# A change to a kernel

A Trainium2 kernel in Tile for eight cores. Each change is traced through the code before it is run; then its result is given, and at the end why.

## The inputs

From the reference program:

~~~python
D_MODEL = 2048
BATCH = 1
SEQ = 256
DEPTH = 1
D_CONV = 512
N_CONV_GROUPS = 4
D_ATT = 1024
N_HEADS = 8
HEAD_DIM = 128
D_CFM = 512
N_CFM_GROUPS = 4
D_MIX = D_CONV + D_ATT + D_CFM
D_IN = 3 * D_CONV + 3 * D_ATT + 2 * D_CFM
SHORT_CONV_W = 3
CFM_CONV_W = 31
MOBA_BLOCK = 256
MOBA_TOPK = 3
Q_CHUNK = 64
N_GROUPS = 4
EXPERTS_PER_GROUP = 8
N_EXPERTS = N_GROUPS * EXPERTS_PER_GROUP
TOPK_IN_GROUP = 2
D_EXPERT = 512
ROW_BLOCK = 128
EPS = 1e-6
NEG = -1e30
kernel_name = 'hymba_parallel_conv_moba_conformer_hmoe'
_drawn_inputs = setup_float32
def setup_float32(seed: int = 0) -> dict:
    key = jax.random.key(0)
    ks = jax.random.split(key, 20)
    L, D = DEPTH, D_MODEL
    def nrm(k, shape, scale):
        return jax.random.normal(k, shape, jnp.float32) * scale
    return {
        'x': nrm(ks[0], (BATCH, SEQ, D), 1.0),
        'norm1_g': 1.0 + nrm(ks[1], (L, D), 0.01),
        'w_in': nrm(ks[2], (L, D, D_IN), D ** -0.5),
        'conv_a_w': nrm(ks[3], (L, SHORT_CONV_W, D_CONV), SHORT_CONV_W ** -0.5),
        'conv_c_w': nrm(ks[4], (L, CFM_CONV_W, D_CFM), CFM_CONV_W ** -0.5),
        'conv_c_b': nrm(ks[5], (L, D_CFM), 0.01),
        'ln_c_g': 1.0 + nrm(ks[6], (L, D_CFM), 0.01),
        'ln_c_b': nrm(ks[7], (L, D_CFM), 0.01),
        'w_out': nrm(ks[8], (L, D_MIX, D), D_MIX ** -0.5),
        'norm2_g': 1.0 + nrm(ks[9], (L, D), 0.01),
        'router_g_w': nrm(ks[10], (L, D, N_GROUPS), D ** -0.5),
        'router_g_b': nrm(ks[11], (L, N_GROUPS), 0.01),
        'router_e_w': nrm(ks[12], (L, D, N_EXPERTS), D ** -0.5),
        'router_e_b': nrm(ks[13], (L, N_EXPERTS), 0.01),
        'w_gate': nrm(ks[14], (L, N_EXPERTS, D, D_EXPERT), D ** -0.5),
        'w_up': nrm(ks[15], (L, N_EXPERTS, D, D_EXPERT), D ** -0.5),
        'w_down': nrm(ks[16], (L, N_EXPERTS, D_EXPERT, D), D_EXPERT ** -0.5),
        'final_g': 1.0 + nrm(ks[17], (D,), 0.01),
    }
def setup_float32(seed=0):
    import zlib
    import numpy as np
    out = dict(_drawn_inputs(seed))
    spreads = {}
    factors = {'norm1_g': 2.909,
     'conv_c_b': 3.441,
     'ln_c_g': 14.004,
     'ln_c_b': 49.054,
     'norm2_g': 3.218,
     'router_g_b': 8.883,
     'router_e_b': 19.693,
     'final_g': 180.779}
    for name, (base, spread) in spreads.items():
        noise = np.random.default_rng([zlib.crc32(name.encode()), seed]).standard_normal(out[name].shape)
        drawn = base * np.exp(spread * noise) if base else spread * noise
        out[name] = __import__('jax').numpy.asarray(drawn.astype(out[name].dtype))
    for name, factor in factors.items():
        out[name] = (out[name] * factor).astype(out[name].dtype)
    return out
def setup_inputs():
    return {k: jnp.asarray(v).astype(jnp.bfloat16) for k, v in setup_float32(0).items()}
~~~

## The kernel

This version passes the check below. Parts that the changes do not touch are left out, as marked.

~~~python
import ml_dtypes
import numpy as np
import concourse.bass as bass
from concourse import mybir
BF = mybir.dt.bfloat16
F16 = mybir.dt.float16
F32 = mybir.dt.float32
ALU = mybir.AluOpType
ACTF = mybir.ActivationFunctionType
AX = mybir.AxisListType
AXES = ("core_a", "core_b", "hbm")
EPS = 1e-6
C = 64
NE = 4
# ... lines 15 to 22 left out
        "router_g_w": (None, AXES, None),
        "router_e_w": (None, AXES, None),
        "w_gate": (None, AXES, None, None),
        "w_up": (None, AXES, None, None),
        "w_down": (None, AXES, None, None),
    }
def _consts(nc):
    p = np.arange(128)
    ident = (p[:, None] == p[None, :]).astype(np.float32)
    tri = (p[:, None] < p[None, :]).astype(np.float32)
    sel = np.zeros((128, 2, 32), np.float32)
    for c in range(2):
        for a in range(16):
            sel[p % 16 == a, c, c * 16 + a] = 1
    iota = np.broadcast_to(np.arange(C, dtype=np.float32), (128, C))
    tb = np.concatenate([tri, sel.reshape(128, 64), iota], 1).astype(ml_dtypes.bfloat16)
    grp = (p[:, None] % 32 == p[None, :] % 32).astype(np.float32) / 2048
    tf = np.concatenate([ident, grp], 1).astype(np.float32)
    own = np.zeros((8, 128, 2, 32), np.float32)
    for r in range(8):
        for a in range(16):
            for c in range(2):
                own[r, 16 * r + a, c, c * 16 + a] = 1
    own = own.reshape(8 * 128, 64).astype(ml_dtypes.bfloat16)
    slope = np.zeros((8, 128, 1), np.float32)
    for r in range(8):
        slope[r] = 2.0 ** (-(r + 1))
    return (
        nc.inline_tensor(ident.astype(ml_dtypes.bfloat16), name="ktab_i"),
        nc.inline_tensor(tb, name="ktab_b"),
        nc.inline_tensor(tf, name="ktab_f"),
        nc.inline_tensor(own, name="ktab_own"),
        nc.inline_tensor(slope.reshape(1024, 1), name="ktab_slope"),
    )
def kernel(tc, ins, outs):
    nc = tc.nc
    out = outs[0][0]
    tab_i, tab_b, tab_f, tab_own, tab_slope = _consts(nc)
    sy, act, dve, pool_e, pe = nc.sync, nc.scalar, nc.vector, nc.gpsimd, nc.tensor
    stream = []
    def load(out_ap, in_ap, depth=5):
        i = sy.dma_start(out=out_ap, in_=in_ap)
        if len(stream) >= depth:
            tc.add_manual_dep(
                i.ins,
                stream[-depth].ins.name,
                mybir.DependencyInfo(mybir.DependencyClass.Sync, mybir.DependencyReason.DATA),
                reason="stream depth",
            )
        stream.append(i)
    with (
        tc.sbuf_pool(name="const", bufs=1) as cst,
        tc.sbuf_pool(name="wts", bufs=1) as wp,
    ):
        st_lg = cst.tile([128, 2, 37], F32, name="lg")
        xn_all = cst.tile([128, 2, 8, 256], BF, name="xn_all")
        identb = cst.tile([128, 128], BF, name="identb")
        tabb = cst.tile([128, 128 + 64 + C], BF, name="tabb")
        tabf = cst.tile([128, 256], F32, name="tabf")
        own = cst.tile([128, 2, 32], BF, name="own")
        slope = cst.tile([128, 1], F32, name="slope")
        gT2 = cst.tile([128, 16], F32, name="gT2")
# ... lines 85 to 90 stand in the diff
        x_sb = wp.tile([128, 2, 2048], BF, name="x_sb", tag="Xg0")
        xv = ins["x"][0].rearrange("(c p) d -> p c d", p=128)
        for q in range(4):
            load(x_sb[:, :, 512 * q : 512 * q + 512], xv[:, :, 512 * q : 512 * q + 512])
        pid_sp = sy.partition_id()
        pid_act = act.partition_id()
        pid_dve = dve.partition_id()
        pid_pool = pool_e.partition_id()
        epst = cst.tile([128, 1], F32, name="epst")
        act.preload_act_table_set("natural_log_exp_and_others")
        pool_e.memset(epst[:], EPS)
        pool_e.memset(onesb[:], 1.0)
        def rsqrt(dst, src, scale, part=slice(0, 128)):
            act.activation(dst, src, ACTF.Ln, bias=epst[part], scale=scale)
            act.activation(dst, dst, ACTF.Exp, scale=-0.5)
        pool_e.memset(onesf[:], 1.0)
        def load_expert(e, slot):
            gs = ins["w_gate"][0, e].rearrange("(p k) f -> p k f", p=128)
            us = ins["w_up"][0, e].rearrange("(p k) f -> p k f", p=128)
            ds_ = ins["w_down"][0, e].rearrange("(k p) f -> p k f", p=128)
            gt, dt_ = [], []
            for q in range(4):
                g = wp.tile([128, 4, 2, 512], BF, name="wgu", tag=f"{slot}g{q}")
                gt.append(g)
                for s in range(2):
                    k0 = 4 * q + 2 * s
                    load(g[:, 2 * s : 2 * s + 2, 0, :], gs[:, k0 : k0 + 2])
                    load(g[:, 2 * s : 2 * s + 2, 1, :], us[:, k0 : k0 + 2])
            for q in range(4):
                d = wp.tile([128, 4, 512], BF, name="wd", tag=f"{slot}d{q}")
                dt_.append(d)
                for s in range(2):
                    load(d[:, 2 * s : 2 * s + 2], ds_[:, 2 * s : 2 * s + 2, 512 * q : 512 * q + 512])
            return gt, dt_
        with tc.sbuf_pool(name="pa", bufs=1) as pa, tc.psum_pool(name="psa", bufs=8) as psp:
            def bank():
                return psp.tile([128, 512], F32, name="bk", tag="bk")
            def bankb():
                return psp.tile([128, 1024], BF, name="bkb", tag="bk")
            ln_src = pa.tile([1, 512], F32, name="ln_src")
            ln_dst = pa.tile([8, 512], F32, name="ln_dst")
            ac_src = pa.tile([128, 2, 256], BF, name="ac_src")
            ac_dst = pa.tile([128, 8, 2, 256], BF, name="ac_dst")
            yb_src = pa.tile([128, 256], F16, name="yb_src")
            yb_dst = pa.tile([128, 8, 256], F16, name="yb_dst")
            st_src = pa.tile([128, 2, 37], F32, name="st_src")
            st_dst = pa.tile([128, 8, 2, 37], F32, name="st_dst")
            xn_src = pa.tile([128, 2, 256], BF, name="xn_src")
            cc_ctx = tc.collective(
                replica_groups=[list(range(8))],
                shared_outs=[ln_dst[:], ac_dst[:], yb_dst[:], st_dst[:], xn_all[:]],
                sems=5,
            )
            cc = cc_ctx.__enter__()
            s_ln, s_ac, s_yb, s_st, s_xn = cc.sems
            gv = pa.tile([16, 128], BF, name="gv")
            act.dma_start(out=gv[:], in_=ins["norm1_g"][0].rearrange("(k p) -> k p", p=128))
            win = ins["w_in"][0].rearrange("(k p) c -> p k c", p=128)
            w12 = wp.tile([128, 16, 256], BF, name="w12", tag="Xg3")
            wq = wp.tile([128, 16, 128], BF, name="wq", tag="Xd0")
            wk = wp.tile([128, 16, 128], BF, name="wk", tag="Xd1")
            wv = wp.tile([128, 16, 128], BF, name="wv", tag="Xd2")
            wb = wp.tile([128, 16, 64], BF, name="wb", tag="Xd3")
            for dst, off, wid in (
                (w12[:, :, 0:64], 512, 64),
                (w12[:, :, 64:128], 4608, 64),
                (w12[:, :, 128:192], 1024, 64),
                (w12[:, :, 192:256], 5120, 64),
                (wq[:], 1536, 128),
                (wk[:], 2560, 128),
                (wv[:], 3584, 128),
                (wb[:], 0, 64),
            ):
                for h in range(2):
                    load(dst[:, 8 * h : 8 * h + 8], win[:, 8 * h : 8 * h + 8, bass.ds(pid_sp * wid + off, wid)])
            cw = pa.tile([31, 128], BF, name="cw")
            dve.memset(cw[:], 0.0)
            pool_e.dma_start(out=cw[28:31, 0:64], in_=ins["conv_a_w"][0])
            pool_e.dma_start(out=cw[:, 64:128], in_=ins["conv_c_w"][0])
            cvec = pa.tile([128, 3], BF, name="cvec")
            dve.memset(cvec[:], 0.0)
            for i, n in enumerate(("conv_c_b", "ln_c_g", "ln_c_b")):
                pool_e.dma_start(out=cvec[64:128, i : i + 1], in_=ins[n][0].rearrange("(p o) -> p o", o=1))
# ... lines 174 to 179 stand in the diff
            pool_e.dma_start(out=rw[:, :, 4:36], in_=ins["router_e_w"][0].rearrange("(m p) e -> p m e", p=128))
            pool_e.dma_start(out=rbias[:, 0:4], in_=ins["router_g_b"][0:1, :].to_broadcast([128, 4]))
            pool_e.dma_start(out=rbias[:, 4:36], in_=ins["router_e_b"][0:1, :].to_broadcast([128, 32]))
            g2l = pa.tile([128, 18], BF, name="g2l")
            pool_e.dma_start(
                out=g2l[:, 0:2],
                in_=ins["norm2_g"][0, bass.ds(pid_pool * 256, 256)].rearrange("(m p) -> p m", p=128),
# ... lines 187 to 235 stand in the diff
            load(wac[0:64], wo[0:512].rearrange("(r p) c -> p r c", p=64))
# ... lines 237 to 268 stand in the diff
                for k in range(16):
# ... lines 270 to 305 stand in the diff
            var, zc = lw[hp, 0:256], lw[hp, 256:512]
            mean = zz[hp, 256:512]
            act.activation(mean, lsum[hp, 0:256], ACTF.Copy, scale=1.0 / 512)
# ... lines 309 to 381 stand in the diff
            tc.psum_pool(name="psf", bufs=1) as psf,
            tc.psum_pool(name="psb", bufs=7) as psp,
        ):
            def bank():
                return psp.tile([128, 512], F32, name="bk", tag="bk")
            def bankb():
                return psp.tile([128, 1024], BF, name="bkb", tag="bk")
# ... lines 389 to 397 stand in the diff
            for c in range(2):
                dve.scalar_tensor_tensor(lg[:, c, 0:36], lg[:, c, 0:36], rstd2[:, c : c + 1], rbias[:], ALU.mult, ALU.add)
            gm = pb.tile([128, 2, 1], F32, name="gm")
            dve.tensor_reduce(gm[:], lg[:, :, 0:4], AX.X, ALU.max)
            eg = pb.tile([128, 2, 4], F32, name="eg")
            dve.tensor_tensor(eg[:], lg[:, :, 0:4], gm[:].to_broadcast([128, 2, 4]), ALU.subtract)
            pen = pb.tile([128, 2, 4], F32, name="pen")
            dve.tensor_scalar(pen[:], eg[:], 0.0, -1e30, ALU.is_lt, ALU.mult)
            act.activation(eg[:], eg[:], ACTF.Exp)
            le = pb.tile([128, 2, 32], F32, name="le")
            mx8 = pb.tile([128, 2, 8], F32, name="mx8")
            for c in range(2):
                dve.tensor_tensor(
                    le[:, c].rearrange("p (g e) -> p g e", g=4),
                    lg[:, c, 4:36].rearrange("p (g e) -> p g e", g=4),
                    pen[:, c, :, None].to_broadcast([128, 4, 8]),
                    ALU.add,
                )
                dve.max(mx8[:, c], le[:, c])
            lel = pb.tile([128, 2, NE], F32, name="lel")
            dve.tensor_copy(lel[:], le[:, :, bass.ds(pid_dve * NE, NE)])
            m1 = pb.tile([128, 2, NE], F32, name="m1")
            m2 = pb.tile([128, 2, NE], F32, name="m2")
            A = pb.tile([128, 2, NE], F32, name="A")
            Ab = pb.tile([128, 2, NE], BF, name="Ab")
            G = pb.tile([128, 2, NE], F32, name="G")
            bc = [128, 2, NE]
            dve.tensor_tensor(m1[:], lel[:], mx8[:, :, 0:1].to_broadcast(bc), ALU.is_equal)
            dve.tensor_tensor(m2[:], lel[:], mx8[:, :, 1:2].to_broadcast(bc), ALU.is_equal)
            dve.tensor_tensor(m2[:], m2[:], m1[:], ALU.is_gt)
            dve.tensor_tensor(Ab[:], m1[:], m2[:], ALU.add)
            dve.tensor_tensor(A[:], m1[:], m2[:], ALU.add)
            pp = bank()
            pe.matmul(pp[:, 0:NE], tri, Ab[:, 0], start=True, stop=True)
            pe.matmul(pp[:, NE : 2 * NE], onesb[:], Ab[:, 0], start=True, stop=False)
            pe.matmul(pp[:, NE : 2 * NE], tri, Ab[:, 1], start=False, stop=True)
            pos = pb.tile([128, 2, NE], F32, name="pos")
            dve.scalar_tensor_tensor(
                pos[:].rearrange("p c e -> p (c e)"), pp[:, 0 : 2 * NE], 1.0, A[:].rearrange("p c e -> p (c e)"), ALU.add, ALU.mult
            )
            dve.tensor_scalar(pos[:], pos[:], -1.0, None, ALU.add)
            P = pb.tile([128, 2, NE, C], BF, name="P")
# ... lines 440 to 446 stand in the diff
            dve.tensor_tensor(e2[:], mx8[:, :, 1:2], mx8[:, :, 0:1], ALU.subtract)
            act.activation(e2[:], e2[:], ACTF.Exp)
            gg = pb.tile([128, 2, 2], F32, name="gg")
            dve.scalar_tensor_tensor(gg[:, :, 0:1], e2[:], 1.0, pg[:], ALU.add, ALU.mult)
            dve.reciprocal(gg[:, :, 0:1], gg[:, :, 0:1])
            dve.tensor_tensor(gg[:, :, 1:2], gg[:, :, 0:1], e2[:], ALU.mult)
            dve.tensor_tensor(m1[:], m1[:], gg[:, :, 0:1].to_broadcast(bc), ALU.mult)
            dve.tensor_tensor(m2[:], m2[:], gg[:, :, 1:2].to_broadcast(bc), ALU.mult)
            dve.tensor_tensor(G[:], m1[:], m2[:], ALU.add)
            h2T = pb.tile([128, 16, NE, C], BF, name="h2T")
            xnf = xn_all[:].rearrange("p c r f -> p c (r f)")
            for k in range(16):
                hp_ = bank()
                for c in range(2):
                    pe.matmul(hp_[:, 0 : NE * C], xnf[:, c, bass.DynSlice(k, 128, step=16)], P[:, c].rearrange("p e s -> p (e s)"), start=(c == 0), stop=(c == 1))
                dst = h2T[:, k].rearrange("p e s -> p (e s)")
                if k % 2:
                    act.activation(dst, hp_[:, 0 : NE * C], ACTF.Copy, scale=gT2[:, k : k + 1])
                else:
                    dve.tensor_scalar(dst, hp_[:, 0 : NE * C], gT2[:, k : k + 1], None, ALU.mult)
            for c in range(2):
                for e in range(NE):
                    dve.tensor_scalar(GPd[:, c, e], iota[:, None, :].to_broadcast([128, 2, C]), pos[:, c, e : e + 1], G[:, c, e : e + 1], ALU.is_equal, ALU.mult)
            gpt = pb.tile([128, NE, 256], BF, name="gpt")
            gps2 = bankb()
            for e in range(NE):
                for c in range(2):
                    pe.transpose(gps2[:, e * 256 + c * 128 : e * 256 + c * 128 + 128], GPd[:, c, e].rearrange("p u s -> p (u s)"), identb[:])
            act.copy(gpt[:].rearrange("p e t -> p (e t)"), gps2[:])
            y_sb = pb.tile([128, NE, 4, 256], BF, name="y_sb")
            def gate_up(e):
                wgt, _ = experts[e]
                gu = bank()
                for k in range(16):
                    for h in range(2):
                        pe.matmul(
                            gu[64 * h : 64 * h + 64, :],
                            h2T[:, k, e],
                            wgt[k // 4][:, k % 4, :, 256 * h : 256 * h + 256],
                            start=(k == 0),
# ... lines 487 to 496 stand in the diff
                for fi in range(2):
                    pe.transpose(ht[:, 128 * fi : 128 * fi + 128], hb[:, 128 * fi : 128 * fi + 128], identb[:])
                hT = pb.tile([128, 2, 2, C], BF, name="hT")
                dve.tensor_copy(hT[:].rearrange("p a b s -> p (a b s)"), ht[:, 0:256])
                return hT
            def down(e, q, hT, dst, i, width=256):
                _, wdt_ = experts[e]
                yp = bank()
                for f in range(4):
                    h, fi = f // 2, f % 2
                    for dh in range(2):
                        pe.matmul(yp[64 * dh : 64 * dh + 64, 0:256], hT[:, fi, h], wdt_[q][:, f, 256 * dh : 256 * dh + 256], start=(f == 0), stop=(f == 3))
                if i % 2:
                    act.copy(dst, yp[:, 0:256])
                else:
                    dve.tensor_copy(dst, yp[:, 0:256])
            for e in range(3):
                hT = gate_up(e)
                for q in range(4):
                    down(e, q, hT, y_sb[:, e, q], q)
            rs_dst = wp.tile([128, 4, 2, 512], BF, name="rs_dst", tag="Bg0")
            rs_src = wp.tile([128, 4, 2, 512], BF, name="rs_src", tag="Bg1")
            fall = wp.tile([128, 8, 512], BF, name="fall", tag="Bg2")
            fo = pb.tile([128, 512], BF, name="fo")
            def scatter(q, banks, es, last):
                for e in es:
                    for c in range(2):
                        for dh in range(2):
                            hs = slice(64 * dh, 64 * dh + 64)
                            pe.matmul(
                                banks[dh][:, 256 * c : 256 * c + 256],
                                gpt[hs, e, 128 * c : 128 * c + 128],
                                y_sb[hs, e, q],
                                start=(e == 0 and c == 0),
                                stop=last,
                                skip_group_check=True,
                            )
            with tc.collective(
                replica_groups=[list(range(8))],
                shared_outs=[rs_dst[:], fall[:]],
                sems=5,
            ) as cc:
                fin = psf.tile([128, 512], F32, name="fin")
                for j in range(4):
                    js = slice(32 * j, 32 * j + 32)
                    for c in range(2):
                        pe.matmul(fin[js, :], own[:, c], xnf[:, c, 512 * j : 512 * j + 512], start=(c == 0), stop=False, tile_position=(0, 32 * j))
                acc = {}
                for q in range(2):
                    acc[q] = [bank(), bank()]
                    scatter(q, acc[q], range(3), False)
                hT = gate_up(3)
                for q in range(4):
                    if q + 1 < 4 and q >= 1:
                        acc[q + 1] = [bank(), bank()]
                        scatter(q + 1, acc[q + 1], range(3), False)
                    down(3, q, hT, y_sb[:, 3, q], 0)
                    scatter(q, acc[q], (3,), True)
                    act.copy(rs_src[:, q, :, 0:256], acc[q][0][:].rearrange("p (c f) -> p c f", c=2))
                    dve.tensor_copy(rs_src[:, q, :, 256:512], acc[q][1][:].rearrange("p (c f) -> p c f", c=2))
                    n = cc.remote_dma_broadcast_einops(
                        rs_dst[:, q], rs_src[:, q], remote_sem=cc.sems[q], rearrange="R (S a) c f -> S (R a) c f", sizes={"a": 16}
                    )
                    cc.wait_inc(cc.sems[q], n, acquire=[rs_dst[:, q]])
                for j in range(4):
                    js = slice(32 * j, 32 * j + 32)
                    for c in range(2):
                        pe.matmul(fin[js, :], sel[:, 32 * c : 32 * c + 32], rs_dst[:, j, c], start=False, stop=(c == 1), tile_position=(0, 32 * j))
                f1 = pb.tile([128, 1], F32, name="f1")
                fs = bank()
                act.activation(fs[:], fin[:], ACTF.Square, accum_out=f1[:])
                fg = pb.tile([128, 512], F32, name="fg")
                dve.tensor_tensor(fg[:], fin[:], gf[:], ALU.mult)
                fb = bank()
                pe.matmul(fb[:, 0:1], grpf, f1[:], start=True, stop=True)
                r3 = pb.tile([128, 1], F32, name="r3")
                rsqrt(r3[:], fb[:, 0:1], 1.0)
                dve.tensor_scalar(fo[:], fg[:], r3[:], None, ALU.mult)
                n = cc.remote_dma_broadcast_einops(fall[:], fo[:], remote_sem=cc.sems[4], repeat="R p f -> S p R f")
                cc.wait_inc(cc.sems[4], n, acquire=[fall[:]])
# ... lines 577 to 582 left out
~~~

## The check

Each version is built for the chip and then run in the instruction-level simulator with its race detector on. The run must end, and the outputs must be finite and agree with the reference within bounds. A version can fail by a data race, a semaphore race, a deadlock, NaN or inf, wrong values, a read of memory that it has not written, or a refusal by the build. The simulator fills memory that was never written with NaN and refuses most reads of bytes that still belong to an earlier tile. Tile gives a tile its slot at its first write; tiles of one tag take their slots in the order in which the code first writes them, while other ready work may be reordered; a deadlock over slots is found when the kernel is built.

## Change 1, to the kernel above

~~~diff
--- before.py
+++ after.py
@@ -85,6 +85,7 @@
         rbias = cst.tile([128, 36], BF, name="rbias")
         tri, sel, iota = tabb[:, 0:128], tabb[:, 128:192], tabb[:, 192 : 192 + C]
         identf, grpf = tabf[:, 0:128], tabf[:, 128:256]
+        gf = cst.tile([128, 512], BF, name="gf")
         onesb = cst.tile([128, 128], BF, name="onesb")
         onesf = cst.tile([128, 128], F32, name="onesf")
         act.dma_start(out=identb[:], in_=tab_i[:])
@@ -174,6 +175,8 @@
             act.dma_start(out=tabf[:], in_=tab_f[:])
             act.dma_start(out=tabb[:], in_=tab_b[:])
             act.dma_start(out=slope[:], in_=tab_slope[bass.ds(pid_act * 128, 128), :])
+            for j in range(4):
+                act.dma_start(out=gf[32 * j : 32 * j + 32], in_=ins["final_g"][512 * j : 512 * j + 512].rearrange("(o f) -> o f", o=1).to_broadcast([32, 512]))
             act.dma_start(out=own[:], in_=tab_own[bass.ds(pid_act * 128, 128), :].rearrange("p (c m) -> p c m", c=2))
             rw = pa.tile([128, 2, 36], BF, name="rw")
             pool_e.dma_start(out=rw[:, :, 0:4], in_=ins["router_g_w"][0].rearrange("(m p) e -> p m e", p=128))
@@ -187,49 +190,17 @@
             )
             pool_e.dma_start(out=g2l[:, 2:18], in_=ins["norm2_g"][0].rearrange("(p k) -> p k", p=128))
             gT = pa.tile([128, 16], F32, name="gT")
-            gps = bankb()
-            pe.transpose(gps[:, 0:16], gv[:], identb[0:16, 0:16])
-            dve.tensor_copy(gT[:], gps[:, 0:16])
+            cwT = pa.tile([128, 31], F32, name="cwT")
+            cvf = pa.tile([128, 5], F32, name="cvf")
+            R = pa.tile([128, 256], F32, name="R")
             hi = wp.tile([128, 16, 256], BF, name="hi", tag="Xg1")
             lo = wp.tile([128, 16, 256], BF, name="lo", tag="Xg2")
-            for kk in range(8):
-                xt = bankb()
-                for j in range(2):
-                    k = 2 * kk + j
-                    for c in range(2):
-                        pe.transpose(xt[:, j * 256 + c * 128 : j * 256 + c * 128 + 128], x_sb[:, c, 128 * k : 128 * k + 128], identb[:])
-                for j in range(2):
-                    k = 2 * kk + j
-                    act.activation(hi[:, k], xt[:, j * 256 : j * 256 + 256], ACTF.Copy, scale=gT[:, k : k + 1])
-                    dve.scalar_tensor_tensor(lo[:, k], xt[:, j * 256 : j * 256 + 256], gT[:, k : k + 1], hi[:, k], ALU.mult, ALU.subtract)
-            def fpa(name, w=256):
-                return pa.tile([128, w], F32, name=name)
             scr = wp.tile([128, 2048], BF, name="scr", tag="Bd3")
             scr2 = wp.tile([128, 2048], BF, name="scr2", tag="Bd2")
-            ss = pa.tile([128, 2], F32, name="ss")
-            act.activation(scr[:], x_sb[:, 0], ACTF.Square, accum_out=ss[:, 0:1])
-            dve.scalar_tensor_tensor(scr2[:], x_sb[:, 1], 1.0, x_sb[:, 1], ALU.mult, ALU.mult, accum_out=ss[:, 1:2])
-            rstd = pa.tile([128, 2], F32, name="rstd")
-            rsqrt(rstd[:], ss[:], 1.0 / 2048)
-            rstdq = pa.tile([128, 2], F32, name="rstdq")
-            dve.tensor_scalar(rstdq[:], rstd[:], 128.0**-0.5, None, ALU.mult)
-            dr = fpa("dr")
-            for c in range(2):
-                dve.tensor_scalar(dr[:, 128 * c : 128 * c + 128], identf, rstd[:, c : c + 1], None, ALU.mult)
-            def project(w, mcols):
-                ps = bank()
-                for k in range(16):
-                    pe.matmul(ps[0:mcols, 0:256], w[:, k], hi[:, k], start=(k == 0), stop=False)
-                    pe.matmul(ps[0:mcols, 0:256], w[:, k], lo[:, k], start=False, stop=(k == 15))
-                return ps
-            p1 = project(w12[:, :, 0:128], 128)
-            rps = bank()
-            pe.matmul(rps[:, 0:256], onesf[:], dr[:], start=True, stop=True)
-            R = fpa("R")
-            act.copy(R[:], rps[:, 0:256])
-            t1 = fpa("t1")
-            dve.tensor_tensor(t1[:], p1[:, 0:256], R[:], ALU.mult)
-            p2 = project(w12[:, :, 128:256], 128)
+            bias = pa.tile([128, 2, 256], F32, name="bias")
+            g2f = pa.tile([128, 2], F32, name="g2f")
+            rwg = pa.tile([128, 2, 36], F32, name="rwg")
+            xl = pa.tile([128, 2, 256], BF, name="xl")
             wac = pa.tile([128, 8, 256], BF, name="wac")
             wyb = pa.tile([128, 8, 256], BF, name="wyb")
             wo = ins["w_out"][0]
@@ -237,32 +208,129 @@
             load(wac[64:128], wo[1536:2048].rearrange("(r p) c -> p r c", p=64))
             load(wyb[:, 0:4], wo[512:1024].rearrange("(r p) c -> p r c", p=128))
             load(wyb[:, 4:8], wo[1024:1536].rearrange("(r p) c -> p r c", p=128))
+            eA = load_expert(0, "A")
+            eB = load_expert(1, "B")
+            def fpa(name, w=256):
+                return pa.tile([128, w], F32, name=name)
+            ms = tc.manual_schedule(engines={mybir.EngineType.PE, mybir.EngineType.Activation, mybir.EngineType.DVE, mybir.EngineType.Pool})
+            ms.__enter__()
+            cbuf = wp.tile([128, 4, 256], F32, name="cbuf", tag="Bd1")
+            zbuf = wp.tile([128, 1024], F32, name="zbuf", tag="Bd0")
+            zp, dr = zbuf[:, 0:286], zbuf[:, 512:768]
+            pT = pa.tile([128, 2, 256], F32, name="pT")
+            pool_e.memset(zp[:, 0:30], 0.0)
+            pool_e.memset(pT[:, 1, 0:128], 0.0)
+            pool_e.tensor_copy(cvf[:, 0:3], cvec[:])
+            pool_e.tensor_scalar(cvf[:, 3:5], cvec[:, 1:3], -1.0, None, ALU.mult)
+            pool_e.iota(bias[:], [[-128, 2], [1, 256]], base=0, channel_multiplier=-1, allow_small_or_imprecise_dtypes=True)
+            pool_e.tensor_scalar(bias[:], bias[:], slope[:], None, ALU.mult)
+            pool_e.affine_select(
+                out=bias[:], in_=bias[:], pattern=[[128, 2], [-1, 256]], compare_op=ALU.is_ge, fill=-1e30, base=0, channel_multiplier=1
+            )
+            pool_e.tensor_copy(g2f[:], g2l[:, 0:2])
+            pool_e.tensor_copy(gT2[:], g2l[:, 2:18])
+            for m in range(2):
+                pool_e.tensor_scalar(rwg[:, m], rw[:, m], g2f[:, m : m + 1], None, ALU.mult)
+            gps = bankb()
+            pe.transpose(gps[:, 0:16], gv[:], identb[0:16, 0:16])
+            dve.tensor_copy(gT[:], gps[:, 0:16])
+            p1 = bank()
+            def xpose(k):
+                xt = bankb()
+                for c in range(2):
+                    pe.transpose(xt[:, c * 128 : c * 128 + 128], x_sb[:, c, 128 * k : 128 * k + 128], identb[:])
+                act.activation(hi[:, k], xt[:, 0:256], ACTF.Copy, scale=gT[:, k : k + 1])
+                dve.scalar_tensor_tensor(lo[:, k], xt[:, 0:256], gT[:, k : k + 1], hi[:, k], ALU.mult, ALU.subtract)
+            def pstep(ps, w, k, mcols=128):
+                pe.matmul(ps[0:mcols, 0:256], w[:, k], hi[:, k], start=(k == 0), stop=False)
+                pe.matmul(ps[0:mcols, 0:256], w[:, k], lo[:, k], start=False, stop=(k == 15))
+            LAG = 5
+            for k in range(16 + LAG):
+                if k < 16:
+                    xpose(k)
+                if k >= LAG:
+                    pstep(p1, w12[:, :, 0:128], k - LAG)
+            ss = pa.tile([128, 2], F32, name="ss")
+            rstd = pa.tile([128, 2], F32, name="rstd")
+            rstdq = pa.tile([128, 2], F32, name="rstdq")
+            act.activation(scr[:], x_sb[:, 0], ACTF.Square, accum_out=ss[:, 0:1])
+            dve.scalar_tensor_tensor(scr2[:], x_sb[:, 1], 1.0, x_sb[:, 1], ALU.mult, ALU.mult, accum_out=ss[:, 1:2])
+            rsqrt(rstd[:], ss[:], 1.0 / 2048)
+            for c in range(2):
+                dve.tensor_scalar(dr[:, 128 * c : 128 * c + 128], identf, rstd[:, c : c + 1], None, ALU.mult)
+            dve.tensor_scalar(rstdq[:], rstd[:], 128.0**-0.5, None, ALU.mult)
+            p2 = bank()
+            for k in range(12):
+                pstep(p2, w12[:, :, 128:256], k)
+            rps = bank()
+            pe.matmul(rps[:, 0:256], onesf[:], dr, start=True, stop=True)
+            act.copy(R[:], rps[:, 0:256])
+            for k in range(12, 16):
+                pstep(p2, w12[:, :, 128:256], k)
             cps = bankb()
             pe.transpose(cps[:, 0:31], cw[:], identb[0:31, 0:31])
-            cwT = pa.tile([128, 31], F32, name="cwT")
             act.copy(cwT[:], cps[:, 0:31])
-            cvf = pa.tile([128, 5], F32, name="cvf")
-            pool_e.tensor_copy(cvf[:, 0:3], cvec[:])
-            pool_e.tensor_scalar(cvf[:, 3:5], cvec[:, 1:3], -1.0, None, ALU.mult)
-            t2 = fpa("t2")
+            t1, t2 = fpa("t1"), fpa("t2")
+            dve.tensor_tensor(t1[:], p1[:, 0:256], R[:], ALU.mult)
             dve.tensor_tensor(t2[:], p2[:, 0:256], R[:], ALU.mult)
-            act.activation(t2[64:128], t2[64:128], ACTF.Exp, scale=-1.0)
-            dve.tensor_scalar(t2[64:128], t2[64:128], 1.0, None, ALU.add)
-            dve.reciprocal(t2[64:128], t2[64:128])
-            zp = fpa("zp", 286)
-            pool_e.memset(zp[:, 0:30], 0.0)
+            hp = slice(64, 128)
+            def sigmoid(dst, src, part, scale=-1.0, bias_=None):
+                if bias_ is None:
+                    act.activation(dst, src, ACTF.Exp, scale=scale)
+                else:
+                    act.activation(dst, src, ACTF.Exp, scale=scale, bias=bias_)
+                act.activation(dst, dst, ACTF.Ln, bias=onesf[part, 0:1])
+                act.activation(dst, dst, ACTF.Exp, scale=-1.0)
+            sigmoid(t2[hp], t2[hp], hp)
             dve.tensor_tensor(zp[:, 30:286], t1[:], t2[:], ALU.mult)
             zz = fpa("zz", 512)
             cv = zz[:, 0:256]
-            dve.tensor_scalar(cv, zp[:, 0:256], cwT[:, 0:1], cvf[:, 0:1], ALU.mult, ALU.add)
-            for j in range(1, 31):
-                dve.scalar_tensor_tensor(cv, zp[:, j : j + 256], cwT[:, j : j + 1], cv, ALU.mult, ALU.add)
-            pq = project(wq, 128)
-            qT = fpa("qT")
+            cv2, cv3 = cbuf[:, 0], cbuf[:, 1]
+            ND = 17
+            dve.tensor_scalar(cv, zp[:, 30:286], cwT[:, 30:31], cvf[:, 0:1], ALU.mult, ALU.add)
+            dve.tensor_scalar(cv2, zp[:, 29:285], cwT[:, 29:30], None, ALU.mult)
+            for i, j in enumerate(range(28, 30 - ND, -1)):
+                o = cv2 if i % 2 else cv
+                dve.scalar_tensor_tensor(o, zp[:, j : j + 256], cwT[:, j : j + 1], o, ALU.mult, ALU.add)
+            act.activation(cv3, zp[:, 0:256], ACTF.Copy, scale=cwT[:, 0:1])
+            for j in range(1, 31 - ND):
+                pr = cbuf[:, 2 + j % 2]
+                act.activation(pr, zp[:, j : j + 256], ACTF.Copy, scale=cwT[:, j : j + 1])
+                pool_e.tensor_tensor(cv3, cv3, pr, ALU.add)
+            dve.tensor_tensor(cv, cv, cv2, ALU.add)
+            dve.tensor_tensor(cv, cv, cv3, ALU.add)
+            act.activation(zz[hp, 256:512], cv[hp], ACTF.Square)
+            pq = bank()
+            for k in range(16):
+                pstep(pq, wq, k)
+            pk = bank()
+            for k in range(16):
+                pstep(pk, wk, k)
+            qT, kT = fpa("qT"), fpa("kT")
             act.copy(qT[:], pq[:, 0:256])
-            pk = project(wk, 128)
-            kT = fpa("kT")
             dve.tensor_tensor(kT[:], pk[:, 0:256], R[:], ALU.mult)
+            lps = bank()
+            pe.matmul(lps[0:1, :], onesf[hp, 0:1], zz[hp, :], start=True, stop=True)
+            act.copy(ln_src[:], lps[0:1, :])
+            n = cc.remote_dma_broadcast_einops(ln_dst[:], ln_src[:], remote_sem=s_ln, repeat="R p f -> S (R p) f")
+            cc.wait_inc(s_ln, n, acquire=[ln_dst[:]])
+            sm = pa.tile([128, 2, 256], F32, name="sm")
+            mx = pa.tile([128, 2, 3], F32, name="mx")
+            sc = [bank(), bank()]
+            for c in range(2):
+                wdt = 128 * (c + 1)
+                pe.matmul(sc[c][:, 0:wdt], qT[:, 128 * c : 128 * c + 128], kT[:, 0:wdt], start=True, stop=True)
+            for c in range(2):
+                wdt = 128 * (c + 1)
+                s = sm[:, c, 0:wdt]
+                dve.scalar_tensor_tensor(s, sc[c][:, 0:wdt], rstdq[:, c : c + 1], bias[:, c, 0:wdt], ALU.mult, ALU.add)
+                dve.tensor_reduce(mx[:, c, 0:1], s, AX.X, ALU.max, negate=True)
+                act.activation(s, s, ACTF.Exp, bias=mx[:, c, 0:1], accum_out=mx[:, c, 1:2])
+            for c in range(2):
+                wdt = 128 * (c + 1)
+                s = sm[:, c, 0:wdt]
+                dve.reciprocal(mx[:, c, 2:3], mx[:, c, 1:2])
+                dve.tensor_scalar(s, s, mx[:, c, 2:3], None, ALU.mult)
             v = pa.tile([128, 2, 128], F32, name="v")
             for c in range(2):
                 pv = bank()
@@ -270,36 +338,23 @@
                     pe.matmul(pv[:, 0:128], hi[:, k, 128 * c : 128 * c + 128], wv[:, k], start=(k == 0), stop=False)
                     pe.matmul(pv[:, 0:128], lo[:, k, 128 * c : 128 * c + 128], wv[:, k], start=False, stop=(k == 15))
                 act.activation(v[:, c], pv[:, 0:128], ACTF.Copy, scale=rstd[:, c : c + 1])
-            p3 = project(wb, 64)
-            bg = t1
-            eA = load_expert(0, "A")
-            eB = load_expert(1, "B")
-            bias = pa.tile([128, 2, 256], F32, name="bias")
-            pool_e.iota(bias[:], [[-128, 2], [1, 256]], base=0, channel_multiplier=-1, allow_small_or_imprecise_dtypes=True)
-            pool_e.tensor_scalar(bias[:], bias[:], slope[:], None, ALU.mult)
-            pool_e.affine_select(
-                out=bias[:], in_=bias[:], pattern=[[128, 2], [-1, 256]], compare_op=ALU.is_ge, fill=-1e30, base=0, channel_multiplier=1
-            )
-            g2f = pa.tile([128, 2], F32, name="g2f")
-            pool_e.tensor_copy(g2f[:], g2l[:, 0:2])
-            pool_e.tensor_copy(gT2[:], g2l[:, 2:18])
-            rwg = pa.tile([128, 2, 36], F32, name="rwg")
-            for m in range(2):
-                pool_e.tensor_scalar(rwg[:, m], rw[:, m], g2f[:, m : m + 1], None, ALU.mult)
-            xl = pa.tile([128, 2, 256], BF, name="xl")
-            dve.tensor_copy(xl[:], x_sb[:, :, bass.ds(pid_dve * 256, 256)])
-            hp = slice(64, 128)
-            act.activation(zz[hp, 256:512], cv[hp], ACTF.Square)
-            lps = bank()
-            pe.matmul(lps[0:1, :], onesf[hp, 0:1], zz[hp, :], start=True, stop=True)
-            act.copy(ln_src[:], lps[0:1, :])
-            n = cc.remote_dma_broadcast_einops(ln_dst[:], ln_src[:], remote_sem=s_ln, repeat="R p f -> S (R p) f")
-            cc.wait_inc(s_ln, n, acquire=[ln_dst[:]])
-            dve.tensor_tensor(bg[0:64], p3[0:64, 0:256], R[0:64], ALU.mult)
-            yac = t2
-            dve.tensor_tensor(yac[0:64], bg[0:64], cv[0:64], ALU.mult)
-            act.copy(ac_src[0:64, 0], yac[0:64])
-            dve.tensor_tensor(ac_src[0:64, 1], yac[0:64], ac_src[0:64, 0], ALU.subtract)
+            for c in range(2):
+                for b in range(c + 1):
+                    tp = bank()
+                    pe.transpose(tp[:, 0:128], sm[:, c, 128 * b : 128 * b + 128], identf)
+                    act.copy(pT[:, b, 128 * c : 128 * c + 128], tp[:, 0:128])
+            p3 = bank()
+            for k in range(8):
+                pstep(p3, wb, k, 64)
+            yps = bank()
+            pe.matmul(yps[:, 0:256], v[:, 0], pT[:, 0], start=True, stop=False)
+            pe.matmul(yps[:, 0:256], v[:, 1], pT[:, 1], start=False, stop=True)
+            act.copy(yb_src[:], yps[:, 0:256])
+            n = cc.remote_dma_broadcast_einops(yb_dst[:], yb_src[:], remote_sem=s_yb, repeat="R p f -> S p R f")
+            cc.wait_inc(s_yb, n, acquire=[yb_dst[:]])
+            for k in range(8, 16):
+                pstep(p3, wb, k, 64)
+            bg, yac = t1, t2
             lsum = bank()
             pe.matmul(lsum[:], onesf[0:8, :], ln_dst[:], start=True, stop=True)
             lw = fpa("lw", 512)
@@ -309,73 +364,52 @@
             dve.tensor_tensor(var, mean, mean, ALU.mult)
             dve.scalar_tensor_tensor(var, lsum[hp, 256:512], 1.0 / 512, var, ALU.mult, ALU.subtract)
             dve.tensor_scalar(var, var, 0.0, None, ALU.max)
+            dve.tensor_tensor(zc, cv[hp], mean, ALU.subtract)
             rsqrt(var, var, 1.0, hp)
-            dve.tensor_tensor(zc, cv[hp], mean, ALU.subtract)
             dve.tensor_tensor(zc, zc, var, ALU.mult)
-            act.activation(var, zc, ACTF.Exp, scale=cvf[hp, 3:4], bias=cvf[hp, 4:5])
+            sigmoid(var, zc, hp, cvf[hp, 3:4], cvf[hp, 4:5])
             dve.tensor_scalar(zc, zc, cvf[hp, 1:2], cvf[hp, 2:3], ALU.mult, ALU.add)
-            dve.tensor_scalar(var, var, 1.0, None, ALU.add)
-            dve.reciprocal(var, var)
+            dve.tensor_tensor(bg[0:64], p3[0:64, 0:256], R[0:64], ALU.mult)
+            dve.tensor_tensor(yac[0:64], bg[0:64], cv[0:64], ALU.mult)
             dve.tensor_tensor(yac[hp], zc, var, ALU.mult)
-            act.copy(ac_src[hp, 0], yac[hp])
-            dve.tensor_tensor(ac_src[hp, 1], yac[hp], ac_src[hp, 0], ALU.subtract)
+            act.copy(ac_src[:, 0], yac[:])
+            dve.tensor_tensor(ac_src[:, 1], yac[:], ac_src[:, 0], ALU.subtract)
             n = cc.remote_dma_broadcast_einops(ac_dst[:], ac_src[:], remote_sem=s_ac, repeat="R p c f -> S p R c f")
             cc.wait_inc(s_ac, n, acquire=[ac_dst[:]])
-            pT = pa.tile([128, 2, 256], F32, name="pT")
-            pool_e.memset(pT[:, 1, 0:128], 0.0)
-            sm = pa.tile([128, 2, 256], F32, name="sm")
-            for c in range(2):
-                wdt = 128 * (c + 1)
-                sc = bank()
-                pe.matmul(sc[:, 0:wdt], qT[:, 128 * c : 128 * c + 128], kT[:, 0:wdt], start=True, stop=True)
-                s = sm[:, c]
-                dve.scalar_tensor_tensor(s[:, 0:wdt], sc[:, 0:wdt], rstdq[:, c : c + 1], bias[:, c, 0:wdt], ALU.mult, ALU.add)
-                mx = pa.tile([128, 3], F32, name=f"mx{c}")
-                dve.tensor_reduce(mx[:, 0:1], s[:, 0:wdt], AX.X, ALU.max, negate=True)
-                act.activation(s[:, 0:wdt], s[:, 0:wdt], ACTF.Exp, bias=mx[:, 0:1], accum_out=mx[:, 1:2])
-                dve.reciprocal(mx[:, 2:3], mx[:, 1:2])
-                dve.tensor_scalar(s[:, 0:wdt], s[:, 0:wdt], mx[:, 2:3], None, ALU.mult)
-                for b in range(c + 1):
-                    tp = bank()
-                    pe.transpose(tp[:, 0:128], s[:, 128 * b : 128 * b + 128], identf)
-                    act.copy(pT[:, b, 128 * c : 128 * c + 128], tp[:, 0:128])
-            yps = bank()
-            pe.matmul(yps[:, 0:256], v[:, 0], pT[:, 0], start=True, stop=False)
-            pe.matmul(yps[:, 0:256], v[:, 1], pT[:, 1], start=False, stop=True)
-            act.copy(yb_src[:], yps[:, 0:256])
-            n = cc.remote_dma_broadcast_einops(yb_dst[:], yb_src[:], remote_sem=s_yb, repeat="R p f -> S p R f")
-            cc.wait_inc(s_yb, n, acquire=[yb_dst[:]])
             xnT = pa.tile([128, 2, 256], F32, name="xnT")
+            dve.tensor_copy(xl[:], x_sb[:, :, bass.ds(pid_dve * 256, 256)])
             xps = [bank(), bank()]
             for m in range(2):
                 for c in range(2):
                     pe.matmul(xps[m][:, 128 * c : 128 * c + 128], xl[:, c, 128 * m : 128 * m + 128], identb[:], start=(c == 0), stop=False, skip_group_check=True)
             for m in range(2):
                 for r in range(8):
-                    for hl in range(2):
-                        pe.matmul(xps[m][:, 0:256], wac[:, r, 128 * m : 128 * m + 128], ac_dst[:, r, hl], start=False, stop=False, skip_group_check=True)
+                    pe.matmul(xps[m][:, 0:256], wyb[:, r, 128 * m : 128 * m + 128], yb_dst[:, r], start=False, stop=False, skip_group_check=True)
             for m in range(2):
                 for r in range(8):
-                    pe.matmul(xps[m][:, 0:256], wyb[:, r, 128 * m : 128 * m + 128], yb_dst[:, r], start=False, stop=(r == 7), skip_group_check=True)
+                    for hl in range(2):
+                        pe.matmul(xps[m][:, 0:256], wac[:, r, 128 * m : 128 * m + 128], ac_dst[:, r, hl], start=False, stop=(r == 7 and hl == 1), skip_group_check=True)
                 if m == 0:
                     act.copy(xnT[:, m], xps[m][:, 0:256])
                 else:
-                    dve.tensor_copy(xnT[:, m], xps[m][:, 0:256])
+                    dve.tensor_copy(xnT[:, m, 0:128], xps[m][:, 0:128])
+                    act.copy(xnT[:, m, 128:256], xps[m][:, 128:256])
+            xp = [bank(), bank()]
             for c in range(2):
                 rp = bank()
                 for m in range(2):
                     pe.matmul(rp[:, 0:36], xnT[:, m, 128 * c : 128 * c + 128], rwg[:, m], start=(m == 0), stop=(m == 1))
                 dve.tensor_copy(st_src[:, c, 0:36], rp[:, 0:36])
-                xp = bank()
                 for m in range(2):
-                    pe.transpose(xp[:, 128 * m : 128 * m + 128], xnT[:, m, 128 * c : 128 * c + 128], identf)
-                act.activation(sm[:, c], xp[:, 0:256], ACTF.Square, accum_out=st_src[:, c, 36:37])
-                dve.tensor_copy(xn_src[:, c], xp[:, 0:256])
+                    pe.transpose(xp[c][:, 128 * m : 128 * m + 128], xnT[:, m, 128 * c : 128 * c + 128], identf)
+                act.activation(sm[:, c], xp[c][:, 0:256], ACTF.Square, accum_out=st_src[:, c, 36:37])
+                dve.tensor_copy(xn_src[:, c], xp[c][:, 0:256])
             n = cc.remote_dma_broadcast_einops(st_dst[:], st_src[:], remote_sem=s_st, repeat="R p c f -> S p R c f")
             cc.wait_inc(s_st, n, acquire=[st_dst[:]])
             n = cc.remote_dma_broadcast_einops(xn_all[:], xn_src[:], remote_sem=s_xn, repeat="R p c f -> S p c R f")
             cc.wait_inc(s_xn, n, acquire=[xn_all[:]])
             dve.tensor_reduce(st_lg[:], st_dst[:].rearrange("p r c f -> p c f r"), AX.X, ALU.add)
+            ms.__exit__(None, None, None)
             cc_ctx.__exit__(None, None, None)
         with (
             tc.sbuf_pool(name="pb", bufs=1) as pb,
@@ -389,9 +423,6 @@
             eX = load_expert(2, "X")
             eC = load_expert(3, "A")
             experts = [eA, eB, eX, eC]
-            gf = pb.tile([128, 512], BF, name="gf")
-            for j in range(4):
-                act.dma_start(out=gf[32 * j : 32 * j + 32], in_=ins["final_g"][512 * j : 512 * j + 512].rearrange("(o f) -> o f", o=1).to_broadcast([32, 512]))
             lg = st_lg
             rstd2 = pb.tile([128, 2], F32, name="rstd2")
             rsqrt(rstd2[:], lg[:, :, 36], 1.0 / 2048)
@@ -440,7 +471,7 @@
             GPd = pb.tile([128, 2, NE, 2, C], BF, name="GPd")
             for c in range(2):
                 for e in range(NE):
-                    dve.tensor_scalar(P[:, c, e], iota, pos[:, c, e : e + 1], rstd2[:, c : c + 1], ALU.is_equal, ALU.mult)
+                    (pool_e if c else dve).tensor_scalar(P[:, c, e], iota, pos[:, c, e : e + 1], rstd2[:, c : c + 1], ALU.is_equal, ALU.mult)
             pg = pb.tile([128, 2, 1], F32, name="pg")
             dve.tensor_reduce(pg[:], eg[:], AX.X, ALU.add)
             e2 = pb.tile([128, 2, 1], F32, name="e2")
@@ -487,10 +518,12 @@
                             stop=(k == 15),
                         )
                 sg = pb.tile([128, 256], F32, name="sg")
-                act.activation(sg[:], gu[:, 0:256], ACTF.Exp, scale=-1.0)
-                dve.tensor_scalar(sg[:], sg[:], 1.0, None, ALU.add)
-                dve.reciprocal(sg[:], sg[:])
-                dve.tensor_tensor(sg[:], sg[:], gu[:, 0:256], ALU.mult)
+                sl = act.activation(sg[:], gu[:, 0:256], ACTF.Silu)
+                if e == 3:
+                    ld = act.preload_act_table_set("natural_log_exp_and_others")
+                    tc.add_manual_dep(
+                        ld.ins, sl.ins.name, mybir.DependencyInfo(mybir.DependencyClass.NoSync, mybir.DependencyReason.DATA), reason="table order"
+                    )
                 hb = pb.tile([128, 256], BF, name="hb")
                 dve.tensor_tensor(hb[:], sg[:], gu[:, 256:512], ALU.mult)
                 ht = bankb()
~~~

### Trace

**Step 1. Hunks in order.**
- Hunks 1, 2 and 5: `gf` moves from pool `pb` to `cst`. Its four ACT DMAs move ahead of the `own` load.
- Hunk 3: the first-phase compute is cut out. `cwT`, `cvf`, `R`, `bias`, `g2f`, `rwg` and `xl` are declared early. `scr` (tag `Bd3`) and `scr2` (tag `Bd2`) are declared but not yet written.
- Hunk 4: `load_expert(0, "A")` and `load_expert(1, "B")` move up to just after the `wac` and `wyb` loads. A manual schedule opens for PE, ACT, DVE and Pool. `cbuf` (tag `Bd1`) and `zbuf` (tag `Bd0`) are new. The transposes, projections, convolution, attention and layer norm are rewritten in a fixed order over the eight `bk` banks.
- Following hunk: the output projection takes `wyb` before `wac`. `xp` becomes two banks, and the schedule closes.
- Hunk with `P`: the c = 1 half goes to Pool.
- Last hunk: the gate becomes `ACTF.Silu`, with a table preload after expert 3.

**Step 2. `gf`.** It is written by `act.dma_start(out=gf[32 * j : 32 * j + 32], ...)`, j = 0..3, covering partitions 0 to 127 in four writes. It is read by `dve.tensor_tensor(fg[:], fin[:], gf[:], ALU.mult)`. The name is the same and the writes come first. `cst` grows by 512 × 2 = 1024 bytes per partition, also while `pa` is open, but `pa` loses `dr` and `zp`, 1024 + 1144 bytes, so `gf` closes.

**Step 3. New PSUM order.** Could PE stall on a bank whose reader stands later?
- There are eight `bk` slots. First writes run `gps`, then `xt` for k = 0..5, then `p1` (at k = LAG = 5), then `xt` for 6..15.
- Each `xt` is read only by the ACT and DVE lines of its own `xpose(k)`, so it comes free without anything later.
- At the middle trip, k = 10, `xt` 10 is written and `pstep(p1, ..., 5)` reads `hi[:, 5]`, filled five trips earlier.
- The last trip, k = 20, runs only `pstep(p1, ..., 15)`, with stop set.
- Then come `p2`, `rps`, `cps`, `pq`, `pk`, `lps`, `sc` twice, `pv` twice, `tp` three times, `p3` and `yps`. `p1` and `p2` are read by `t1` and `t2`, which come before `pq` in the code.
- `p3` stays open across `yps` and `lsum`, but those are other banks, so its accumulation bits are untouched. It is read at `bg[0:64]`.
- Later, `xps` twice, `xp` twice and two `rp` make at most six.

No tile with eight predecessors needs a bank whose reader comes after it. The PSUM order holds.

**Step 4. The `xps` flags.** With c = 0, start clears the bank's bits. With c = 1, start=False lands on columns 128:256, whose bits are clear, and so overwrites. This matches the Trainium skill's page on PSUM, by which a matmul without the clearing flag overwrites where the bit is clear. Afterwards `wyb` and `wac` add over columns 0:256. The last `wac` matmul carries stop. The sum is the same terms in a new order.

**Step 5. Tags `Bd0` to `Bd3`.** `wp` has `bufs=1`, so each tag has one slot. Who writes each tag first, in code order?
- `load_expert(1, "B")` runs `d = wp.tile([128, 4, 512], BF, name="wd", tag=f"{slot}d{q}")` for q = 0..3, giving tags `Bd0`, `Bd1`, `Bd2` and `Bd3`. For s = 0 and 1 it calls `load(d[:, 2 * s : 2 * s + 2], ...)`. These SP DMAs are the first writes of the four `wd` tiles.
- After them in the code comes `pool_e.memset(zp[:, 0:30], 0.0)`, where `zp` is `zbuf[:, 0:286]`. This is the first write of `zbuf`, tag `Bd0`.
- After that, `act.activation(scr[:], x_sb[:, 0], ACTF.Square, ...)` first writes `scr` (`Bd3`). `scr2` (`Bd2`) is first written by the DVE line below it.
- The first write of `cbuf` (`Bd1`) is `dve.tensor_scalar(cv2, ...)`, with `cv2` as `cbuf[:, 0]`.

The sizes are 4 × 512 × 2 = 4096 bytes for `wd`, 4 × 256 × 4 = 4096 for `cbuf`, 1024 × 4 = 4096 for `zbuf` and 2048 × 2 = 4096 for `scr`. They share slots exactly, so size is not the problem. The order is.

**Step 6. Does declaring `scr` and `scr2` earlier help?** Their `wp.tile` calls do stand above `load_expert`. A slot, however, is given at the first write, and the first writes of `scr` and `scr2` stand below the loads. In the old text, the `scr` and `scr2` writes stood above `eB = load_expert(1, "B")`, so the weights followed the scratch. `zp` was then a `pa` tile with no `B` tag. The change reverses the order on all four tags.

**Step 7. When does a `wd` tile of expert 1 give its slot back?**
- Its readers are the matmuls in `down(1, q, ...)`, with `wdt_[q][:, f, ...]`, in the `for e in range(3)` loop of the second phase.
- Those use `hT` from `gate_up(1)`, which reads `h2T`, made from `xn_all` and `P`.
- `xn_all` is filled by the broadcast of `xn_src`, which comes from `xnT`, `xps`, `wac` and `ac_dst`. That leads back through `yac` to `t2` and `zz`, computed from `zp` and `cbuf`.

So `zbuf` waits for `Bd0` to be released by `down(1, 0)`, and `down(1, 0)` needs the value that starts from `zbuf`. `Bd1` closes the same ring through `cbuf`. `dr`, at `zbuf[:, 512:768]`, adds `R` to it.

**Step 8. Can the scheduler escape by putting the SP loads later?** SP is not in the manual schedule, so its loads may move against other work. Tiles of one tag, though, are first written in code order, and the `wd` loads come first on each of the four tags. They also depend on nothing from compute, only on DRAM and the stream depth of 5. Pool is in the manual schedule, so the `zp` memset heads the Pool work there: the iota, `cvf` and `rwg` all queue behind it. The wait never clears, and the cycle is visible when slots are assigned.

**Step 9. The remaining places.**
- `pool_e.tensor_scalar(P[:, c, e], iota, ...)` has only SBUF operands, so the PSUM ban on GpSimd is not touched.
- `pool_e.tensor_tensor(cv3, cv3, pr, ALU.add)` also stays in SBUF.
- The convolution taps are complete: DVE takes 30, 29 and 28 down to 14, which is 17, and ACT with Pool takes 0 and 1..13, which is 14, for 31 in all.
- `sigmoid` computes exp(−ln(1 + exp(−x))), which is right, with `onesf` set earlier.
- `Silu` of the gate replaces x times the sigmoid. The Trainium skill lists it among ScalarE's functions, and the added edge orders the table reload after the last one.
- `mx` is one tile indexed by c, with each column written before it is read.

None of these fails.

**Step 10. Weighing.** The reversal on tags `Bd0` to `Bd3` needs no particular timing, since it follows from the code order of first writes with one slot per tag. It is met at build time, before any value exists. Nothing else found competes with it. The forecast is that the build will report a deadlock over slots, with `zbuf` first and `cbuf`, `scr` and `scr2` caught the same way.

Verdict before the run: it deadlocks (chance of passing: 5 in 100).

### Result

The version deadlocked.

~~~text
concourse.bass_interp.DeadlockException: Deadlock detected!
Tile zbuf_282 (needed by I-284, InstMemset from kernel.py::221) is waiting for a slot of tag 'Bd0' of pool 'wts' (bufs=1); all of that tag's slots are held by wd_267.
Tile scr2_204 (needed by I-417, InstTensorScalarPtr from kernel.py::257) is waiting for a slot of tag 'Bd2' of pool 'wts' (bufs=1); all of that tag's slots are held by wd_273.
Tile scr_203 (needed by I-416, InstActivation from kernel.py::256) is waiting for a slot of tag 'Bd3' of pool 'wts' (bufs=1); all of that tag's slots are held by wd_276.
Tile wgu_842 (needed by I-843, InstDMACopy from kernel.py::64) is waiting for a slot of tag 'Xg0' of pool 'wts' (bufs=1); all of that tag's slots are held by x_sb_113.
Tile wgu_847 (needed by I-848, InstDMACopy from kernel.py::64) is waiting for a slot of tag 'Xg1' of pool 'wts' (bufs=1); all of that tag's slots are held by hi_201.
If the tiles on a line above must be live at the same time, raise bufs= for their tag or give some of them another tag.
Core 0, ins I-285, InstMemset from kernel.py::222 deadlocked waiting for instruction I-284, InstMemset from kernel.py::221 to start in instruction I-285
Core 0, ins I-286, InstTensorCopy from kernel.py::223 deadlocked waiting for instruction I-285, InstMemset from kernel.py::222 to start in instruction I-286
Core 0, ins I-287, InstTensorScalarPtr from kernel.py::224 deadlocked waiting for instruction I-286, InstTensorCopy from kernel.py::223 to start in instruction I-287
Core 0, ins I-288, InstIota from kernel.py::225 deadlocked waiting for instruction I-287, InstTensorScalarPtr from kernel.py::224 to start in instruction I-288
Core 0, ins I-289, InstTensorScalarPtr from kernel.py::226 deadlocked waiting for instruction I-288, InstIota from kernel.py::225 to complete in instruction I-289
Core 0, ins I-292, InstRegisterMove from kernel.py::227 deadlocked waiting for instruction I-289, InstTensorScalarPtr from kernel.py::226 to start in instruction I-292
[cut]
~~~

## Trying a fix

Steps 5 to 8 found this: `wd_267`, `wd_273` and `wd_276` hold `Bd0`, `Bd2` and `Bd3` before `zbuf_282`, `scr2_204` and `scr_203`. The repair must trace expert 1's loads after all four scratch tiles, `cbuf` included; the final `cv3` addition ends their use.

~~~diff
--- before.py
+++ after.py
@@ -210,5 +210,4 @@
             load(wyb[:, 4:8], wo[1024:1536].rearrange("(r p) c -> p r c", p=128))
             eA = load_expert(0, "A")
-            eB = load_expert(1, "B")
             def fpa(name, w=256):
                 return pa.tile([128, w], F32, name=name)
@@ -300,4 +299,5 @@
             dve.tensor_tensor(cv, cv, cv2, ALU.add)
             dve.tensor_tensor(cv, cv, cv3, ALU.add)
+            eB = load_expert(1, "B")
             act.activation(zz[hp, 256:512], cv[hp], ACTF.Square)
             pq = bank()
~~~

All four scratch tiles now take their `B` slots first, and nothing they need depends on expert 1. The `Xg0` and `Xg1` waits should clear once `xl` and the projections run. Space is unchanged. The new risk is that SP loads are traced inside the manual schedule, whose engine set omits SP. The bank order and the `Silu` table change have not yet been run, so a hidden second fault remains possible, but less likely than a pass. Chance of passing: 85 in 100.

The patched version stopped with an error in the simulator.

~~~text
concourse.bass_interp.WorkerFailure: Worker process crashed during simulation: 1 (exit code 1), 2 (exit code 1), 3 (exit code 1), 4 (exit code 1), 5 (exit code 1), 6 (exit code 1), 7 (exit code 1), 8 (exit code 1)
Worker 1 raised AssertionError: Valid range for Ln on the Scalar Engine is [-1.8446744073709552e19, 1.8446744073709552e19], got 3.3058817e20
(The other workers' errors are in this exception's `raised`, and on stderr.)
~~~

### A second try, on top of the first

The slot fault is gone; it hid a range fault in `sigmoid`. Worker 1 ran `Ln` on 3.3058817e20, above 1.8446744073709552e19. With bias 1, `Ln` receives 1 + exp(-x), so x is near -47. The call `sigmoid(var, zc, hp, cvf[hp, 3:4], cvf[hp, 4:5])` can reach that: `ln_c_g` is scaled by 14.004, and a normalised value near -3.4 suffices. The call on `t2` sees a projection of spread about 2.909, so 47 would be some sixteen spreads. The `rsqrt` inputs are mean squares and variances, far smaller. The change replaced an add of 1.0 and `dve.reciprocal` by `Ln` and `Exp`. A repair must keep the large value from `Ln`; only the call with a bias needs the old form, so the branch for it suffices.

~~~diff
--- before.py
+++ after.py
@@ -279,4 +279,7 @@
                 else:
                     act.activation(dst, src, ACTF.Exp, scale=scale, bias=bias_)
+                    dve.tensor_scalar(dst, dst, 1.0, None, ALU.add)
+                    dve.reciprocal(dst, dst)
+                    return
                 act.activation(dst, dst, ACTF.Ln, bias=onesf[part, 0:1])
                 act.activation(dst, dst, ACTF.Exp, scale=-1.0)
~~~

The layer-norm gate again forms 1 / (1 + exp(-x)) as the passing kernel did, and `Ln` no longer sees its large exponential. The `t2` call keeps the new form with small arguments. The two DVE lines work in place on `var` and stand before its product with `zc`, so no engine waits on a later line. Unrun parts remain: the output projection order, the Pool half of `P`, and `Silu` with its preload. They leave a moderate risk. Chance of passing: 86 in 100.

The patched version passed the check.

The run confirms both edits together, though not on a chip: the patch cures the deadlock and keeps the over-range value from `Ln`. Dropping `Ln` on `t2` was not needed. The patch gives up the early place of expert 1's loads and the change's form of the layer-norm gate, which uses DVE again. The first try's "must" is too strong: by the slot rule the scratch could instead take other tags, where SBUF has room, and the loads could stand directly below the first write of `cbuf`. Neither was run. The sigmoid could be mended at its call.

## Why change 1 failed

The pool `wts` has `bufs=1`. By the Tile rule stated under the check, a tile takes its slot at its first write, and tiles of one tag take it in code order. Before the change, the `scr` and `scr2` writes stood above `eB = load_expert(1, "B")`, and `zp` was a `pa` tile. In the change, expert 1's `wd` tiles take `Bd0` to `Bd3` first and hold them until `down(1, q, ...)` has read them, and those matmuls need values whose computation must first write the scratch tiles.

The runs showed a second fault behind the deadlock. The simulator bounds the argument of `Ln`, so exp(-x) may not pass through it where x is strongly negative. In the places of both `sigmoid` calls the passing kernel used an add and `dve.reciprocal`, and neither needs that bound.

On a chip. The build stops while the instructions are being ordered, so no program exists and nothing reaches a chip.

The trace in hindsight. The forecast of a deadlock was right. Steps 5, 7 and 8 decided it.
- Step 1, false: "Hunks 1, 2 and 5: `gf` moves". The removal from `pb` is in hunk 7. Hunk 5 holds attention lines, so the output projection that the step puts in the "Following hunk" after hunk 4 is in hunk 6.
- Step 3, false: "`p3` stays open across `yps` and `lsum`". The last `pstep(p3, wb, k, 64)`, with stop set, stands above the `lsum` matmul, so `p3` is open across `yps` only.
- Step 6, false: "The change reverses the order on all four tags". Only `Bd2` and `Bd3` are reversed. In the printed lines `Bd0` and `Bd1` gain `zbuf` and `cbuf`, new tiles written after the weights. Step 10 repeats it as "reversal on tags `Bd0` to `Bd3`".
- Step 9, false: "None of these fails". The `sigmoid` identity holds in exact arithmetic, but the first try stopped on the range of its `Ln`. The step did not ask how large exp(-x) becomes.

The message lists no `cbuf` line, so its wait follows from the code alone. The patched version keeps `Silu`, the Pool half of `P` and the bank order, and passed. No step rested on left-out lines.

To carry over. When a change moves a prefetch up or places scratch under the weights' tags, list the first writes of each tag in code order. For each tile that must wait for a slot, check that no access, read or write, to the earlier tile whose slot it needs depends on it, for example through data, through a wait for another slot or through the order of an engine's queue. When it rewrites a function through `Ln`, also bound the argument from the scales of the inputs.
